# Two-layer hybrid trunk with gating, recurrence, attention and gated convolutional feed-forward blocks

A Trainium2 kernel in Tile, and a series of changes to it. Each change is traced through the code, then its result is given.

The kernel keeps five residual token tiles `ys` in SBUF and in its main products multiplies with operands split into `F32R` high and low parts, three matmuls per product, accumulated in PSUM. Most weights are loaded on the sync queue through `rpool`, split by ScalarE and GpSimd into `wpool` pairs, prefetched by `pump` and handed out by `take`. `project` adds gated products into `ys`, and a `Norm` normalises each tile and turns it into the transposed `h` of the next sub-layer, with zeroed columns 128:130, or, in the last norm, writes it to `o_y`. The later modulation vectors and the scaled residual update run as generators in `back`, which `tick` advances between the main steps. Tracked accesses to each tile, together with the slots of each pool, order the engines.

## The inputs

The reference program's inputs, by name, type and shape:

~~~text
x_prompt: float32 [1, 128, 1024]
x_sample: float32 [1, 512, 1024]
cache_mla_ckv: float32 [1, 1, 256, 256]
cache_mla_krope: float32 [1, 1, 256, 32]
state_rglru: float32 [1, 1, 2, 512]
c: float32 [1, 1024]
c_ctx: float32 [1024]
w_mod: float32 [2, 1024, 6144]
b_mod: float32 [2, 6144]
ln1_g: float32 [2, 1024]
ln1_b: float32 [2, 1024]
ln2_g: float32 [2, 1024]
ln2_b: float32 [2, 1024]
even_w_in: float32 [1, 1024, 1536]
even_w_s: float32 [1, 4, 128, 128]
even_b_s: float32 [1, 4, 128]
even_w_pool: float32 [1, 4, 128, 128]
even_pool_scale: float32 [1, 512]
even_w_out: float32 [1, 1024, 1024]
odd_w_in: float32 [1, 1024, 1696]
rg_conv_w: float32 [1, 4, 512]
rg_conv_b: float32 [1, 512]
rg_w_a: float32 [1, 2, 8, 64, 64]
rg_b_a: float32 [1, 2, 512]
rg_w_x: float32 [1, 2, 8, 64, 64]
rg_b_x: float32 [1, 2, 512]
rg_lam: float32 [1, 2, 512]
mla_q_g: float32 [1, 384]
mla_kv_g: float32 [1, 256]
mla_w_uq: float32 [1, 384, 8, 96]
mla_w_uk: float32 [1, 256, 8, 64]
mla_w_uv: float32 [1, 256, 8, 64]
odd_w_out: float32 [1, 1024, 1024]
ffn_w_up: float32 [2, 1024, 5632]
ffn_conv_w: float32 [2, 3, 5632]
ffn_conv_b: float32 [2, 5632]
ffn_w_down: float32 [2, 2816, 1024]
~~~

## The kernel

This version passes the check below. Parts that the changes do not touch are left out, as marked.

~~~python
import math
from contextlib import ExitStack
import numpy as np
import concourse.bass as bass
import concourse.tile as tile
from concourse import mybir
from concourse.masks import make_identity
from concourse._compat import with_exitstack
F32 = mybir.dt.float32
F32R = mybir.dt.float32r
I32 = mybir.dt.int32
AF = mybir.ActivationFunctionType
ALU = mybir.AluOpType
AX = mybir.AxisListType
PSUM = bass.MemoryType.PSUM
DRAM = bass.MemoryType.DRAM
D = 1024
T = 642
LAT0 = 130
G = ((0, 258, 254), (258, 384, 512))
Z0 = 254
TOK = (0, 130, 258, 386, 514)
DFF = 2816
NP = 22
PIECES = (0, 4, 8, 12, 16, 18, 22)
ALPHA = math.sqrt(2.0)
LN_EPS = 1e-5
RMS_EPS = 1e-6
ATTN_SCALE = 1.0 / math.sqrt(96.0)
MAGIC = float(0x5F3759DF)
V_FFN, V_PS, V_CW, V_CB, V_BA, V_BX, V_LAM, V_H0, V_QG, V_C, V_BM, V_LN, V_B0, V_N = 0, 352, 356, 372, 376, 384, 392, 400, 408, 411, 427, 523, 587, 603
def stream(i):
    return 0 if i == 0 else 1
@with_exitstack
def tile_hybrid_trunk(ctx, tc, xT, x, vecs, tabs, wm0, wm1, wmT, crow, grow, lnrow, bs, w_u, w_v, w_p, w_s, w_pool, w_eo,
                      w_xr, w_gr, w_qkv, w_rg, w_uq, w_uk, w_uv, w_oo, ckvT, krT, w_up, w_dn,
                      o_y, o_ckv, o_kr, o_st):
    nc = tc.nc
    dve, act, pe, pool, sp = nc.vector, nc.scalar, nc.tensor, nc.gpsimd, nc.sync
    cpool = ctx.enter_context(tc.tile_pool(name="cpool", bufs=1))
    spool = ctx.enter_context(tc.tile_pool(name="spool", bufs=18))
    ypool = ctx.enter_context(tc.tile_pool(name="ypool", bufs=5))
    wpool = ctx.enter_context(tc.tile_pool(name="wpool", bufs=12))
    rpool = ctx.enter_context(tc.tile_pool(name="rpool", bufs=4))
    tpool = ctx.enter_context(tc.tile_pool(name="tpool", bufs=6))
    mpool = ctx.enter_context(tc.tile_pool(name="mpool", bufs=12))
    vpool = ctx.enter_context(tc.tile_pool(name="vpool", bufs=2))
    psA = ctx.enter_context(tc.tile_pool(name="psA", bufs=2, space=PSUM))
    psB = ctx.enter_context(tc.tile_pool(name="psB", bufs=4, space=PSUM))
    dpool = ctx.enter_context(tc.tile_pool(name="dpool", bufs=1, space=DRAM))
    uid = [0]
    def nm(s):
        uid[0] += 1
        return f"{s}_{uid[0]}"
    def S(shape, dt=F32):
        return spool.tile(shape, dt, tag="s", name=nm("s"))
    def W(shape, dt=F32):
        return wpool.tile(shape, dt, tag="w", name=nm("w"))
    def R(shape):
        return rpool.tile(shape, F32, tag="r", name=nm("r"))
    def Tm(shape, dt=F32):
        return tpool.tile(shape, dt, tag="t", name=nm("t"))
    def M(shape, dt=F32):
        return mpool.tile(shape, dt, tag="m", name=nm("m"))
    def Y(shape):
        return ypool.tile(shape, F32, tag="y", name=nm("y"))
    def V(shape):
        return vpool.tile(shape, F32, tag="v", name=nm("v"))
    def A():
        return psA.tile([128, 1024], F32, tag="A", name=nm("A"))
    def B():
        return psB.tile([128, 512], F32, tag="B", name=nm("B"))
    def f(ap):
        return ap.bitcast(F32)
    def split(hi, lo, src, hi_eng, lo_eng):
        if hi_eng is act:
            act.copy(hi, src)
        else:
            hi_eng.tensor_copy(hi, src)
        lo_eng.tensor_tensor(lo, src, f(hi), ALU.subtract)
    queue = []
    ready = []
    loaded = []
    hold = [2]
    def want(src, shape, scale=None):
        queue.append((src, shape, scale))
    def load():
        src, shape, scale = queue.pop(0)
        raw = R(shape)
        sp.dma_start(raw, src)
        loaded.append((raw, shape, scale))
    def prep():
        if not loaded:
            load()
        raw, shape, scale = loaded.pop(0)
        if scale is not None:
            dve.tensor_scalar(raw, raw, scale, ATTN_SCALE, ALU.mult, ALU.mult)
        hi, lo = W(shape, F32R), W(shape, F32R)
        split(hi, lo, raw, act, pool)
        ready.append((hi, lo))
    def pump():
        while len(ready) < 6 - hold[0] and (queue or loaded):
            if len(loaded) < 2 and queue:
                load()
            prep()
        while len(loaded) < 2 and queue:
            load()
    def take():
        if not ready:
            prep()
        u = ready.pop(0)
        return u
    def mm3(out, terms):
        n = len(terms)
        for i, (ah, al, bh, bl) in enumerate(terms):
            pe.matmul(out, ah, bh, start=i == 0, stop=False)
            pe.matmul(out, ah, bl, start=False, stop=False)
            pe.matmul(out, al, bh, start=False, stop=i == n - 1)
    def rsqrt(v, n):
        i = M([128, n], I32)
        r = M([128, n])
        t = M([128, n])
        dve.tensor_scalar(i, v.bitcast(I32), 1, None, ALU.logical_shift_right)
        dve.tensor_scalar(r.bitcast(I32), i, -1.0, MAGIC, ALU.mult, ALU.add)
        for _ in range(3):
            dve.tensor_tensor(t, r, r, ALU.mult)
            dve.tensor_tensor(t, t, v, ALU.mult)
            dve.tensor_scalar(t, t, -0.5, 1.5, ALU.mult, ALU.add)
            dve.tensor_tensor(r, r, t, ALU.mult)
        return r
    back = []
    def tick(n=1):
        for _ in range(n):
            while back:
                try:
                    next(back[0])
                    break
                except StopIteration:
                    back.pop(0)
    def drain(k=0):
        while len(back) > k:
            tick()
    vec = cpool.tile([128, V_N], F32, name="vec")
    sp.dma_start(vec, vecs)
    ident = cpool.tile([128, 128], F32, name="ident")
    make_identity(nc, ident)
    tab = cpool.tile([128, 192], F32, name="tab")
    sc32 = cpool.tile([128, 8, 32], F32, name="sc32")
    pool.memset(sc32, 0.0)
    act.activation(sc32[:, :, 0:2], vec[:, V_C:V_C + 16].rearrange("p (k s) -> p k s", s=2), AF.Silu)
    mc = [cpool.tile([128, 6, 2, 8], F32, name=f"mc{l}") for l in range(2)]
    scr = [[dpool.tile([2, D], F32, name=f"scr{l}_{i}") for i in range(6)] for l in range(2)]
    SA1, SB1, SG1, SA2, SB2, SG2 = range(6)
    def lnc(l, j):
        o = V_LN + (l * 4 + j) * 8
        return vec[:, o:o + 8].unsqueeze(1).to_broadcast([128, 2, 8])
    def bmc(l, m):
        o = V_BM + (l * 6 + m) * 8
        return vec[:, o:o + 8].unsqueeze(1).to_broadcast([128, 2, 8])
    def rows_out(l, items):
        n = len(items)
        ps = B()
        col = M([128, n, 2, 8])
        for q, (i, ap) in enumerate(items):
            dve.tensor_copy(col[:, q], ap)
        pe.transpose(ps[:16 * n, :128], col.rearrange("p n s k -> p (n s k)"), ident)
        row = Tm([16 * n, 128])
        act.copy(row, ps[:16 * n, :128])
        for q, (i, ap) in enumerate(items):
            sp.dma_start(scr[l][i].rearrange("s (k f) -> (s k) f", f=128), row[16 * q:16 * q + 16, :])
    def finish_a(l):
        a, b, s = M([128, 2, 8]), M([128, 2, 8]), M([128, 2, 8])
        m = mc[l]
        dve.tensor_scalar(s, m[:, 1], 1.0, None, ALU.add)
        dve.tensor_tensor(a, s, lnc(l - 1, 2), ALU.mult)
        dve.tensor_tensor(b, s, lnc(l - 1, 3), ALU.mult)
        dve.tensor_tensor(b, b, m[:, 0], ALU.add)
        rows_out(l, [(SA1, a), (SB1, b)])
    def finish_b(l):
        a, b, s = M([128, 2, 8]), M([128, 2, 8]), M([128, 2, 8])
        m = mc[l]
        dve.tensor_scalar(s, m[:, 4], 1.0, None, ALU.add)
        dve.tensor_tensor(a, s, lnc(l, 0), ALU.mult)
        dve.tensor_tensor(b, s, lnc(l, 1), ALU.mult)
        dve.tensor_tensor(b, b, m[:, 3], ALU.add)
        rows_out(l, [(SA2, a), (SB2, b)])
    def mod_cols(l, m, k, cb):
        raw = R([128, D])
        sp.dma_start(raw, wmT[l, m * 8 + k])
        junk = Tm([128, D], mybir.dt.bfloat16)
        for s in range(2):
            dve.scalar_tensor_tensor(junk, raw, 1.0, cb[s], ALU.mult, ALU.mult, accum_out=mc[l][:, m, s, k:k + 1])
    def add_bm(l, m):
        dve.tensor_tensor(mc[l][:, m], mc[l][:, m], bmc(l, m), ALU.add)
    def mod_vec(l, ms, cb):
        for m in ms:
            for k in range(8):
                mod_cols(l, m, k, cb)
                yield
            add_bm(l, m)
            if m == 1:
                finish_a(l)
            elif m == (3, 4)[l]:
                finish_b(l)
            elif m == 2:
                rows_out(l, [(SG1, mc[l][:, 2])])
            elif m == 5:
                rows_out(l, [(SG2, mc[l][:, 5])])
            yield
    def mod_pe(l, ms):
        ps = B()
        for k in range(8):
            for h in range(2):
                raw = R([128, 2, 512])
                sp.dma_start(raw, wm1[k, h])
                for jj in range(2):
                    j = 2 * h + jj
                    pe.matmul(ps[32 * j:32 * j + 32, :], sc32[:, k, :], raw[:, jj, :],
                              start=k == 0, stop=k == 7, tile_position=(0, 32 * j))
            yield
        r = Tm([128, 512])
        act.copy(r, ps)
        yield
        pt = B()
        for b in range(4):
            pe.transpose(pt[:, b * 128:(b + 1) * 128], r[:, b * 128:(b + 1) * 128], ident)
        p4 = pt.rearrange("p (m h r) -> p m h r", m=2, h=2)
        for q, m in enumerate(ms):
            for h in range(2):
                dve.tensor_copy(mc[l][:, m, :, h::2],
# ... lines 231 to 233 left out
        yield
    def bc_load(src):
        t = S([128, D])
        sp.dma_start(t, src.to_broadcast([128, D]))
        return t
    def mod_bc(l, i):
        return [bc_load(scr[l][i][s:s + 1]) for s in range(2)]
    def ln_row(l, j):
        return bc_load(lnrow[:, (l * 4 + j) * D:(l * 4 + j + 1) * D])
    def new_h():
        hi = [S([128, 2, T], F32R) for _ in range(4)]
        lo = [S([128, 2, T], F32R) for _ in range(4)]
        return hi, lo
    def pad_h(h):
        for t in h[0] + h[1]:
            pool.memset(f(t[:, :, 128:130]), 0.0)
    def to_h(h, i, ht, half):
        hi, lo = h
        c = slice(TOK[i], TOK[i] + 128)
        ps = B()
        for k in range(4):
            pe.transpose(ps[:, k * 128:(k + 1) * 128], ht[half][:, k * 128:(k + 1) * 128], ident)
        p4 = ps.rearrange("p (k t) -> p k t", k=4)
        for b in range(2):
            s = half * 2 + b
            split(hi[s][:, :, c], lo[s][:, :, c], p4[:, 2 * b:2 * b + 2, :], act, dve)
    def hk(h, k, sl):
        return h[0][k // 2][:, k % 2, sl], h[1][k // 2][:, k % 2, sl]
    def group(u, h, out, g):
        s, n, c = G[g]
        mm3(out[:, c:c + n],
            [(u[0][:, k * 128:(k + 1) * 128], u[1][:, k * 128:(k + 1) * 128], *hk(h, k, slice(s, s + n))) for k in range(8)])
    def ntile(u, h, out):
        group(u, h, out, 0)
        group(u, h, out, 1)
    ys = [None] * 5
    class Norm:
        def __init__(self, l, j, nxt):
            self.l, self.j, self.nxt = l, j, nxt
            self.ht = [None] * 5
            if nxt is None:
                self.gb = [ln_row(l, j), ln_row(l, j + 1)]
            else:
                self.ab, self.bb = mod_bc(nxt[0], nxt[1]), mod_bc(nxt[0], nxt[1] + 1)
                self.h = new_h()
                self.padded = False
        def chain(self, i, last):
            y = ys[i]
            st = M([128, 12])
            mv = M([128, 2])
            for half in range(2):
                dve.bn_stats(st[:, half * 6:half * 6 + 6], y[:, half * 512:half * 512 + 512])
            dve.bn_aggr(mv, st)
            ve = M([128, 1])
            dve.tensor_scalar(ve, mv[:, 1:2], LN_EPS, None, ALU.add)
            r = rsqrt(ve, 1)
            nb = M([128, 1])
            if self.nxt is None:
                a, b = self.gb
            else:
                a, b = self.ab[stream(i)], self.bb[stream(i)]
            if last or self.nxt is None:
                ht = [Tm([128, 512]), Tm([128, 512])]
                for half in range(2):
                    sl = slice(half * 512, half * 512 + 512)
                    dve.scalar_tensor_tensor(ht[half], y[:, sl], mv[:, 0:1], a[:, sl], ALU.subtract, ALU.mult)
                    dve.scalar_tensor_tensor(ht[half], ht[half], r, b[:, sl], ALU.mult, ALU.add)
                    if self.nxt is None:
                        sp.dma_start(o_y[i][:, sl], ht[half])
            if self.nxt is not None:
                dve.scalar_tensor_tensor(nb, mv[:, 0:1], -1.0, r, ALU.mult, ALU.mult)
                act.activation(y, y, AF.Identity, bias=nb, scale=r)
                if not last:
                    ht = [Tm([128, 512]), Tm([128, 512])]
                    for half in range(2):
                        sl = slice(half * 512, half * 512 + 512)
                        dve.tensor_tensor(ht[half], y[:, sl], a[:, sl], ALU.mult)
                        pool.tensor_tensor(ht[half], ht[half], b[:, sl], ALU.add)
            self.ht[i] = ht
        def turn(self, i):
            if i == 0:
                pad_h(self.h)
            for half in range(2):
                to_h(self.h, i, self.ht[i], half)
        def lazy(self):
            agb = [ln_row(self.l, self.j), ln_row(self.l, self.j + 1)]
            yield
            yield
            for t in agb:
                act.mul(t, t, ALPHA)
                yield
            for i in range(5):
                for t, op in zip(agb, (ALU.mult, ALU.add)):
                    pool.tensor_tensor(ys[i], ys[i], t, op)
                    yield
    def accumulate(i, half, ps, gate, eng):
        sl = slice(half * 512, half * 512 + 512)
        t = Tm([128, 512])
        dve.tensor_tensor(t, ps, gate[stream(i)][:, sl], ALU.mult)
        eng.tensor_tensor(ys[i][:, sl], ys[i][:, sl], t, ALU.add)
    def project(src, ks, wu, gate, norm=None, nxt=None):
        for i in range(5):
            c = slice(TOK[i], TOK[i] + 128)
            last = norm is not None and i == 4
            for half in range(2):
                sl = slice(half * 512, half * 512 + 512)
                ps = B()
                mm3(ps, [(src[0][k // 2][:, k % 2, c], src[1][k // 2][:, k % 2, c], wu[n][0][:, sl], wu[n][1][:, sl])
                         for n, k in enumerate(ks)])
                accumulate(i, half, ps, gate, dve if last and half else pool)
            if norm is None:
                tick(2)
                continue
            if norm.nxt is not None and i >= 2:
                norm.turn(i - 2)
            norm.chain(i, last)
        if nxt is not None:
            next(nxt)
            norm.turn(3)
            next(nxt)
            norm.turn(4)
    def ffn(l, h):
        def plan():
            prev = None
            for q in range(len(PIECES) - 1):
                a, b = PIECES[q], PIECES[q + 1]
                for p in range(a, b):
                    yield ("up", p)
                if prev:
                    for p in range(*prev):
                        yield ("dn", p)
                prev = (a, b)
            for p in range(*prev):
                yield ("dn", p)
        for kind, p in plan():
            if kind == "up":
                want(w_up[l, 2 * p], [128, D])
                want(w_up[l, 2 * p + 1], [128, D])
            else:
                want(w_dn[l, p], [128, D])
        def conv(ps, p, gv):
            z = ps[:, Z0:Z0 + T]
            t = Tm([128, T])
            o = V_FFN + ((l * NP + p) * 2 + gv) * 4
            w0, w1, w2, cb = (vec[:, o + q:o + q + 1] for q in range(4))
            act.activation(t, z, AF.Identity, bias=cb, scale=w1)
            dve.scalar_tensor_tensor(t[:, 1:], z[:, :T - 1], w0, t[:, 1:], ALU.mult, ALU.add)
            dve.scalar_tensor_tensor(t[:, :T - 1], z[:, 1:], w2, t[:, :T - 1], ALU.mult, ALU.add)
            return t
        gate = []
        piece = [None]
        def finish(p, tg, tv):
            act.activation(tg, tg, AF.Silu)
            dve.tensor_tensor(tv, tv, tg, ALU.mult)
            gh, gl, a = piece[0]
            q = p - a
            split(gh[q // 2][:, q % 2, :], gl[q // 2][:, q % 2, :], tv, act, dve)
        def new_piece(q):
            a, b = PIECES[q], PIECES[q + 1]
            nb = (b - a + 1) // 2
            piece[0] = ([S([128, 2, T], F32R) for _ in range(nb)], [S([128, 2, T], F32R) for _ in range(nb)], a)
        def first():
            us = [take(), take()]
            ps = [A(), A()]
            group(us[0], h, ps[0], 0)
            yield
            group(us[1], h, ps[1], 0)
            yield
            new_piece(0)
            ts_ = []
            for gv in range(2):
                group(us[gv], h, ps[gv], 1)
                ts_.append(conv(ps[gv], 0, gv))
            finish(0, *ts_)
            gate.extend(mod_bc(l, SG2))
        def up(q):
            a, b = PIECES[q], PIECES[q + 1]
            if q:
                new_piece(q)
            for p in range(max(a, 1), b):
                t2 = []
                for gv in range(2):
                    hold[0] = 2
                    u = take()
                    pump()
                    ps = A()
                    ntile(u, h, ps)
                    t2.append(conv(ps, p, gv))
                    tick()
                finish(p, *t2)
            return piece[0]
        def down(q, g, norm=None, nxt=None):
            a, b = PIECES[q], PIECES[q + 1]
            hold[0] = 6
            wu = [take() for _ in range(a, b)]
            hold[0] = 4
            pump()
            project(g, range(b - a), wu, gate, norm, nxt)
        def rest(make_norm, nxt_sub):
            prev = None
            n = len(PIECES) - 1
            for q in range(n):
                g = up(q)
                if prev is not None:
                    down(*prev)
                prev = (q, g)
            drain()
            norm = make_norm()
            nxt = nxt_sub(norm.h) if nxt_sub else None
            down(*prev, norm, nxt and nxt.start)
            if nxt is not None:
                next(nxt.start, None)
                back.append(norm.lazy())
            return nxt
        return first(), rest
    class Sub:
        def __init__(self, start, rest):
            self.start, self.rest = start, rest
    def out_proj(wo, ycat, gate_idx, make_norm, nxt_sub):
        gate = mod_bc(*gate_idx)
        for half in range(2):
            hold[0] = 6
            wu = [take() for _ in range(4)]
            hold[0] = 4
            pump()
            if half == 0:
                project(ycat, range(4), wu, gate)
            else:
                drain()
                norm = make_norm()
                nxt = nxt_sub(norm.h)
                pump()
                project(ycat, range(4, 8), wu, gate, norm, nxt.start)
                next(nxt.start, None)
                back.append(norm.lazy())
        return nxt
    def even_first():
        want(w_v[0], [128, 2, 512])
        want(w_u[0], [128, D])
        want(w_u[1], [128, D])
        for k in range(1, 4):
            want(w_v[k], [128, 2, 512])
        for n in range(2, 4):
            want(w_u[n], [128, D])
        for n in range(4):
            want(w_p[n], [128, D])
        for k in range(8):
# ... lines 481 to 483 left out
        def load_j(j):
            ts_ = [S([128, 2, 512]) for _ in range(4)]
            for q in range(4):
                sp.dma_start(ts_[q], wm0[j, q])
            wj.append(ts_)
        def load_x(b):
            t = S([128, 2, T])
            sp.dma_start(t, xT[b])
            xs.append(t)
        load_j(0)
# ... lines 494 to 501 left out
        prep()
        load_x(3)
        prep()
        sp.dma_start(tab, tabs)
        vu = [None] * 4
        vu[0], u0, u1 = take(), take(), take()
        for k in range(1, 4):
            vu[k] = take()
        bm1 = cpool.tile([128, 16], F32, name="bm1")
        dve.tensor_scalar(bm1, vec[:, V_B0:V_B0 + 16], 1.0, None, ALU.add)
        m0 = cpool.tile([128, 2, 4, 4], F32, name="m0")
        h = new_h()
        pad_h(h)
        psu = [A(), A()]
        psv = [B(), B()]
        def mod(j):
            ps = B()
            for k in range(8):
                g = k % 4
                pe.matmul(ps[32 * g:32 * g + 32, :], sc32[:, k, :], wj[j][k // 2][:, k % 2, :],
                          start=k < 4, stop=k >= 4, tile_position=(0, 32 * g))
            r = Tm([128, 512])
            act.copy(r, ps)
            return r
        def turn(j, r):
            pt = B()
            for b in range(4):
                pe.transpose(pt[:, b * 128:(b + 1) * 128], r[:, b * 128:(b + 1) * 128], ident)
            p4 = pt.rearrange("p (b g s) -> p s b g", b=4, s=32)
            for s in range(2):
                dve.tensor_reduce(m0[:, s, j, :], p4[:, s], AX.X, ALU.add)
                dve.tensor_tensor(m0[:, s, j, 0:2], m0[:, s, j, 0:2], vec[:, V_B0 + 4 * j:V_B0 + 4 * j + 2], ALU.add)
                dve.tensor_tensor(m0[:, s, j, 2:4], m0[:, s, j, 2:4], bm1[:, 4 * j + 2:4 * j + 4], ALU.add)
            for q in range(2):
                hi, lo = h[0][j][:, q, :], h[1][j][:, q, :]
                t = Tm([128, T])
                pool.memset(t[:, 128:130], 0.0)
                for s, (a, b) in enumerate(((0, 128), (LAT0, T))):
                    sh, sc = m0[:, s, j, q:q + 1], m0[:, s, j, 2 + q:3 + q]
                    act.activation(hi[:, a:b], xs[j][:, q, a:b], AF.Identity, bias=sh, scale=sc)
                    dve.tensor_scalar(t[:, a:b], xs[j][:, q, a:b], sc, sh, ALU.mult, ALU.add)
                dve.tensor_tensor(lo, t, f(hi), ALU.subtract)
        def products(k):
            for n, u in enumerate((u0, u1)):
                w = (u[0][:, k * 128:(k + 1) * 128], u[1][:, k * 128:(k + 1) * 128])
                for (s, m, c) in G:
                    part(psu[n][:, c:c + m], w, hk(h, k, slice(s, s + m)), k)
            for i in range(2):
                w = (vu[k // 2][0][:, k % 2, :], vu[k // 2][1][:, k % 2, :])
                part(psv[i], hk(h, k, slice(TOK[i], TOK[i] + 128)), w, k)
        def part(out, a, b, k):
            pe.matmul(out, a[0], b[0], start=k == 0, stop=False)
            pe.matmul(out, a[0], b[1], start=False, stop=False)
            pe.matmul(out, a[1], b[0], start=False, stop=k == 7)
        r = mod(0)
        turn(0, r)
        for j in range(1, 4):
            r = mod(j)
            products(2 * j - 2)
            products(2 * j - 1)
            turn(j, r)
        products(6)
        products(7)
        return h, vu, psu, psv
    def even_mixer(make_norm, nxt_sub):
# ... lines 567 to 569 left out
        def v_chain(i, ps):
            v = vt[i // 2][:, i % 2, :]
            act.activation(v, ps, AF.Gelu_apprx_tanh)
            st = M([128, 6])
            mv = M([128, 2])
            dve.bn_stats(st, v)
            dve.bn_aggr(mv, st)
            ve = M([128, 1])
            dve.tensor_scalar(ve, mv[:, 1:2], LN_EPS, None, ALU.add)
            r = rsqrt(ve, 1)
            dve.tensor_scalar(v, v, mv[:, 0:1], r, ALU.subtract, ALU.mult)
        def u_out(n, ps):
            act.activation(us[n // 2][:, n % 2, :], ps[:, Z0:Z0 + T], AF.Gelu_apprx_tanh)
# ... lines 583 to 586 left out
        bsb = S([128, 4, 128])
        sp.dma_start(bsb, bs.to_broadcast([128, 512]))
        wst = S([128, 4, 128])
        sp.dma_start(wst, w_s)
        back.append(mod_pe(0, (2, 4)))
        for i in range(2, 5):
            c = slice(TOK[i], TOK[i] + 128)
            ps = B()
            mm3(ps, [(*hk(h, k, c), vu[k // 2][0][:, k % 2, :], vu[k // 2][1][:, k % 2, :]) for k in range(8)])
            v_chain(i, ps)
        hold[0] = 2
        pump()
        cb = [V([128, D]) for _ in range(2)]
        for s, t in enumerate(cb):
            sp.dma_start(t, crow[s:s + 1].to_broadcast([128, D]))
            act.activation(t, t, AF.Silu)
        for n in range(2, 4):
            u = take()
            pump()
            ps = A()
            ntile(u, h, ps)
            u_out(n, ps)
            tick(2)
        back.append(mod_vec(0, (3,), cb))
        wp_raw = R([128, 4, 128])
        sp.dma_start(wp_raw, w_pool)
        wp = (W([128, 4, 128], F32R), W([128, 4, 128], F32R))
        split(wp[0], wp[1], wp_raw, act, pool)
        ycat = ([None] * 4, [None] * 4)
        def gating(n):
# ... lines 617 to 620 left out
            for i in range(5):
                c = Z0 + TOK[i]
                pe.matmul(ps[:, c:c + 128], vt[i // 2][:, i % 2, n * 128:(n + 1) * 128], wst[:, n, :], start=True, stop=True)
            t = Tm([128, T])
            pool.memset(t[:, 128:130], 0.0)
            dve.tensor_tensor(t[:, 0:128], ps[:, Z0:Z0 + 128], bsb[:, n, :], ALU.add)
            dve.tensor_tensor(t[:, LAT0:].rearrange("p (i t) -> p i t", i=4),
                              ps[:, Z0 + LAT0:Z0 + T].rearrange("p (i t) -> p i t", i=4),
                              bsb[:, n:n + 1, :].to_broadcast([128, 4, 128]), ALU.add)
            dve.tensor_tensor(t, t, us[n // 2][:, n % 2, :], ALU.mult)
            split(ycat[0][n // 2][:, n % 2, :], ycat[1][n // 2][:, n % 2, :], t, act, dve)
        PW = 672
        def pooled(n, ps):
            pb = Tm([128, PW])
            for (a, b) in ((0, 8), (136, 152), (664, 672)):
                pool.memset(pb[:, a:b], 0.0)
            act.copy(pb[:, 8:136], ps[:, Z0:Z0 + 128])
            act.copy(pb[:, 152:664], ps[:, Z0 + LAT0:Z0 + T])
            cur, a, b, d = pb, 0, PW, 1
            for step in range(n + 1):
                nx = Tm([128, PW])
                lo_, hi_ = (1, 0) if step == 0 else (d // 2, d // 2)
                a, b = a + lo_, b - hi_
                dve.tensor_tensor(nx[:, a:b], cur[:, a - lo_:b - lo_], cur[:, a + hi_:b + hi_], ALU.add)
# ... lines 645 to 658 left out
        def pool_out(n, qs):
            if n % 2 == 0:
                for t in ycat:
                    t[2 + n // 2] = S([128, 2, T], F32R)
            ps = A()
            for (s, m, c) in G:
                mm3(ps[:, c:c + m], [(wp[0][:, n, :], wp[1][:, n, :], qs[:, 0, s:s + m], qs[:, 1, s:s + m])])
            z = ps[:, Z0:Z0 + T]
            sc = vec[:, V_PS + n:V_PS + n + 1]
            yh, yl = ycat[0][2 + n // 2][:, n % 2, :], ycat[1][2 + n // 2][:, n % 2, :]
            act.activation(yh, z, AF.Identity, scale=sc)
            dve.scalar_tensor_tensor(yl, z, sc, f(yh), ALU.mult, ALU.subtract)
# ... lines 671 to 716 left out
    rg = cpool.tile([128, 24], F32, name="rg")
    hb = cpool.tile([128, 16], F32, name="hb")
    def rg_consts():
        s = softplus_neg(vec[:, V_LAM:V_LAM + 8])
        dve.tensor_scalar(rg[:, 0:8], s, -2.0, None, ALU.mult)
        dve.tensor_scalar(rg[:, 8:16], s, -4.0, None, ALU.mult)
        dve.tensor_scalar(hb, vec[:, V_BA:V_BA + 16], 0.5, None, ALU.mult)
    def odd_mixer(h):
# ... lines 725 to 743 left out
        stt = cpool.tile([128, 2, 4], F32, name="stt")
# ... lines 745 to 747 left out
        def conv(c, ps):
            z = ps[:, Z0:Z0 + T]
            xc = Tm([128, T])
            cw = [vec[:, V_CW + 4 * c + j:V_CW + 4 * c + j + 1] for j in range(4)]
            act.activation(xc, z, AF.Identity, bias=vec[:, V_CB + c:V_CB + c + 1], scale=cw[1])
            dve.scalar_tensor_tensor(xc[:, 1:], z[:, :T - 1], cw[0], xc[:, 1:], ALU.mult, ALU.add)
            dve.scalar_tensor_tensor(xc[:, :T - 1], z[:, 1:], cw[2], xc[:, :T - 1], ALU.mult, ALU.add)
            dve.scalar_tensor_tensor(xc[:, :T - 2], z[:, 2:], cw[3], xc[:, :T - 2], ALU.mult, ALU.add)
            xs = S([128, 2, T], F32R)
            split(xs[:, 0, :], xs[:, 1, :], xc, act, dve)
            xcs[c], xss[c] = xc, xs
        def first():
            us = [take(), take()]
            ps = [A(), A()]
            group(us[0], h, ps[0], 0)
            yield
            group(us[1], h, ps[1], 0)
            yield
            for c in range(2):
                group(us[c], h, ps[c], 1)
                conv(c, ps[c])
        def gates(c):
            gw = take()
            pump()
            tr, ti = S([128, 2, T]), S([128, 2, T])
            for d in range(2):
                for w in range(2):
                    ps = A()
                    for (s_, n_, c_) in G:
                        mm3(ps[:, c_:c_ + n_], [(gw[0][:, 2 * d + w, :], gw[1][:, 2 * d + w, :], xss[c][:, 0, s_:s_ + n_], xss[c][:, 1, s_:s_ + n_])])
                    b = hb[:, 8 * w + 4 * d + c:8 * w + 4 * d + c + 1]
                    act.activation((ti if w else tr)[:, d, :], ps[:, Z0:Z0 + T], AF.Tanh, bias=b, scale=0.5)
            back.append(rg_chain(c, xcs[c], tr, ti))
        def rg_chain(c, xc, tr, ti):
            th, m = S([128, 2, T]), S([128, 2, T])
            for d in range(2):
                k2 = rg[:, 4 * d + c:4 * d + c + 1]
                k4 = rg[:, 8 + 4 * d + c:8 + 4 * d + c + 1]
                act.activation(th[:, d, :], tr[:, d, :], AF.Tanh, bias=k2, scale=k2)
                act.activation(tr[:, d, :], tr[:, d, :], AF.Exp, bias=k4, scale=k4)
            yield
            dve.tensor_scalar(tr, tr, 0.5, 0.5, ALU.mult, ALU.add)
            dve.scalar_tensor_tensor(m, th, 1.0, tr, ALU.subtract, ALU.mult)
            yield
            dve.scalar_tensor_tensor(tr, m, 2.0, tr, ALU.add, ALU.mult)
# ... lines 793 to 795 left out
            dve.scalar_tensor_tensor(m, th, 1.0, tr, ALU.add, ALU.mult)
            act.activation(th, th, AF.Sqrt, scale=-1.0)
            pool.tensor_tensor(ti, ti, tr, ALU.mult)
            pool.memset(m[:, :, 128:130], 0.0)
            yield
            pool.tensor_tensor(ti, ti, th, ALU.mult)
            pool.memset(ti[:, :, 128:130], 0.0)
            pool.tensor_copy(ti[:, 0, 129:130], vec[:, V_H0 + c:V_H0 + c + 1])
            yield
            yield
            dve.tensor_tensor_scan(tr[:, 0, :], m[:, 0, :], ti[:, 0, :], 0.0, ALU.mult, ALU.add)
            dve.tensor_tensor_scan(tr[:, 1, ::-1], m[:, 1, ::-1], ti[:, 1, ::-1], vec[:, V_H0 + 4 + c:V_H0 + 5 + c], ALU.mult, ALU.add)
            yield
            pool.tensor_copy(stt[:, 0, c:c + 1], tr[:, 0, 127:128])
            pool.tensor_copy(stt[:, 1, c:c + 1], tr[:, 1, 0:1])
            if c % 2 == 0:
                hsum.append(S([128, 2, T]))
            dve.tensor_tensor(hsum[c // 2][:, c % 2, :], tr[:, 0, :], tr[:, 1, :], ALU.add)
            yield
        def rest(make_norm, nxt_sub):
            spill = dpool.tile([5, 128, D], F32, name="spill")
            drain()
            for i in range(5):
                sp.dma_start(spill[i], ys[i])
            kvgb = cpool.tile([128, 256], F32, name="kvgb")
            sp.dma_start(kvgb, grow.to_broadcast([128, 256]))
            for c in range(2, 4):
                hold[0] = 2
                u = take()
                pump()
                ps = A()
                ntile(u, h, ps)
                conv(c, ps)
                gates(c - 2)
                tick(2)
            krt = S([32, 896])
            sp.dma_start(krt[:, 128:384], krT)
            ckh = [W([128, 896], F32R) for _ in range(2)]
            ckl = [W([128, 896], F32R) for _ in range(2)]
            raw = R([128, 2, 256])
            sp.dma_start(raw, ckvT)
            for k in range(2):
                split(ckh[k][:, 128:384], ckl[k][:, 128:384], raw[:, k, :], act, pool)
            zs = [Y([128, 672]) for _ in range(5)]
            def qkv(g, i, qu):
                c = slice(TOK[i], TOK[i] + 128)
                ps = B()
                mm3(ps[:, :336], [(*hk(h, k, c), qu[k // 3][0][:, k % 3, :], qu[k // 3][1][:, k % 3, :]) for k in range(8)])
                act.copy(zs[i][:, g * 336:g * 336 + 336], ps[:, :336])
            def kv_chain(i):
                z = zs[i]
                ss = M([128, 1])
                jk = Tm([128, 256])
                act.activation(jk, z[:, 0:256], AF.Square, scale=1.0 / 16.0, accum_out=ss)
                dve.tensor_scalar(ss, ss, RMS_EPS, None, ALU.add)
                r = rsqrt(ss, 1)
                dve.scalar_tensor_tensor(z[:, 0:256], z[:, 0:256], r, kvgb, ALU.mult, ALU.mult)
                kr = z[:, 256:288]
                if i == 0:
                    sp.dma_start(o_ckv, z[:, 0:256])
                    sp.dma_start(o_kr, kr)
                else:
                    rope(kr, i - 1, 1)
            def kv_turn(i):
                z = zs[i]
                ps = B()
                for k in range(2):
                    pe.transpose(ps[:, k * 128:(k + 1) * 128], z[:, k * 128:k * 128 + 128], ident)
                pe.transpose(ps[:32, 256:384], z[:, 256:288], ident)
                ck = slice(0, 128) if i == 0 else slice(256 + 128 * i, 384 + 128 * i)
                for k in range(2):
                    split(ckh[k][:, ck], ckl[k][:, ck], ps[:, k * 128:(k + 1) * 128], act, dve)
                act.copy(krt[:, ck], ps[:32, 256:384])
            def q_chain(i):
                z = zs[i]
                ss = M([128, 1])
                jk = Tm([128, 384])
                act.activation(jk, z[:, 288:672], AF.Square, scale=1.0 / math.sqrt(384.0), accum_out=ss)
                dve.tensor_scalar(ss, ss, RMS_EPS, None, ALU.add)
                r = rsqrt(ss, 1)
                dve.tensor_scalar(z[:, 288:672], z[:, 288:672], r, None, ALU.mult)
            qlh = [None] * 2
            qll = [None] * 2
            def q_turn(i):
                z = zs[i]
                ps = B()
                for k in range(3):
                    pe.transpose(ps[:, k * 128:(k + 1) * 128], z[:, 288 + k * 128:416 + k * 128], ident)
                p3 = ps.rearrange("p (k t) -> p k t", t=128)
                cq = slice(i * 128, i * 128 + 128)
                split(qlh[0][:, :, cq], qll[0][:, :, cq], p3[:, 0:2, :], act, dve)
                split(qlh[1][:, :, cq], qll[1][:, :, cq], p3[:, 2:3, :], act, dve)
# ... lines 888 to 952 left out
            def kt_of(j, hh):
                return kts[hh][j % (1 + hh)]
            qTs = [None] * 4
            def front_q(j):
                hi, lo = S([96, 2, 640], F32R), S([96, 2, 640], F32R)
                for hh in range(2):
                    ps = A()
                    hd = 2 * j + hh
                    for i in range(5):
                        pe.transpose(ps[:96, i * 128:(i + 1) * 128], qt[i][:, hd * 96:(hd + 1) * 96], ident)
                    split(hi[:, hh, :], lo[:, hh, :], ps[:96, :640], act, dve)
                qTs[j] = (hi, lo)
            def front_k(j):
                ps = A()
                for (s_, n_) in ((0, 384), (384, 512)):
                    mm3(ps[:, 128 + s_:128 + s_ + n_],
                        [(uk[0][:, k, j * 128:(j + 1) * 128], uk[1][:, k, j * 128:(j + 1) * 128], ckh[k][:, s_:s_ + n_], ckl[k][:, s_:s_ + n_]) for k in range(2)])
                for hh in range(2):
                    kt = kt_of(j, hh)
                    split(kt[0][0:64, :], kt[1][0:64, :], ps[64 * hh:64 * hh + 64, 128:1024], act, dve)
            def score(j, hh, i, n0, n1, out):
                q = (qTs[j][0][:, hh, i * 128:(i + 1) * 128], qTs[j][1][:, hh, i * 128:(i + 1) * 128])
                kt = kt_of(j, hh)
                mm3(out, [(q[0], q[1], kt[0][:, n0:n1], kt[1][:, n0:n1])])
# ... lines 977 to 995 left out
            def pturn(i, p):
                t6 = S([128, 6, 128])
                for (a, b) in ((0, 1),) if i == 0 else ((0, 4), (4, 6)):
                    ps = B()
                    for k in range(a, b):
                        pe.transpose(ps[:, (k - a) * 128:(k - a + 1) * 128], p[:, k * 128:(k + 1) * 128], ident)
                    src = ps[:, :(b - a) * 128].rearrange("p (k t) -> p k t", t=128)
                    if a:
                        dve.tensor_copy(t6[:, a:b, :], src)
                    else:
                        act.copy(t6[:, a:b, :], src)
                return t6
# ... lines 1008 to 1028 left out
            ORDER = ((0, 0), (0, 1), (0, 2), (1, 0), (0, 3), (1, 1), (0, 4), (1, 2), (1, 3), (1, 4))
# ... lines 1030 to 1076 left out
    def sub(maker, *args):
        return lambda h: Sub(*maker(*args, h))
# ... lines 1079 to 1084 left out
_INS = ["xT", "x", "vecs", "tabs", "wm0", "wm1", "wmT", "crow", "grow", "lnrow", "bs", "w_u", "w_v", "w_p", "w_s", "w_pool", "w_eo",
        "w_xr", "w_gr", "w_qkv", "w_rg", "w_uq", "w_uk", "w_uv", "w_oo", "ckvT", "krT", "w_up", "w_dn"]
_OUTS = [("o_y", (5, 128, D)), ("o_ckv", (128, 256)), ("o_kr", (128, 32)), ("o_st", (128, 8))]
def _tables():
# ... lines 1089 to 1097 left out
    col = np.tile(np.arange(64, dtype=np.float32), 8)
# ... lines 1099 to 1102 left out
    def feat(v):
        v = v.reshape(-1, 128)
        return v.T
    def ntiles(w):
        k, n = w.shape
        return w.reshape(k // 128, 128, n // 128, 128).transpose(2, 1, 0, 3).reshape(n // 128, 128, k)
# ... lines 1109 to 1168 left out
def kernel(**inputs):
# ... lines 1170 to 1174 left out
    for name in _INS:
        a = np.ascontiguousarray(src[name])
        arrays[f"in_{name}_dram"] = a
        args.append(nc.dram_tensor(f"in_{name}_dram", a.shape, mybir.dt.from_np(a.dtype), kind="ExternalInput").ap())
    for name, shape in _OUTS:
        args.append(nc.dram_tensor(name, shape, F32, kind="ExternalOutput").ap())
# ... lines 1181 to 1188 left out
~~~

## The check

Each version is built for the chip and then run in the instruction-level simulator with its race detector on. The run must end, and the outputs must be finite and agree with the reference within bounds. A version can fail by a data race (a PSUM bank conflict among them), a semaphore race, a deadlock, NaN or inf, wrong values, a read of memory that it has not written, or a refusal by the build. The simulator fills memory that was never written with NaN and refuses most reads of bytes that still belong to an earlier tile. Tile gives a tile its slot at its first write; tiles of one tag take their slots in the order in which the code first writes them, while other ready work may be reordered; a deadlock over slots is found when the kernel is built.

## Change 1, to the kernel above

~~~diff
--- before.py
+++ after.py
@@ -200,7 +200,7 @@
             add_bm(l, m)
             if m == 1:
                 finish_a(l)
-            elif m == (3, 4)[l]:
+            elif m == 4:
                 finish_b(l)
             elif m == 2:
                 rows_out(l, [(SG1, mc[l][:, 2])])
~~~

The change makes `mod_vec` call `finish_b(l)` after `m == 4` for both layers, where layer 0 previously called it after `m == 3`. Two things are to be checked: whether a call for layer 0 still reaches `finish_b(0)` before `mod_bc` reads `scr[0][SA2]` and `scr[0][SB2]`, and whether `mc[l][:, 3]` and `mc[l][:, 4]` are both complete wherever `finish_b` reads them.

Layer 0 gets its modulation parts 2, 3 and 4 from two generators in `even_mixer`: `mod_pe(0, (2, 4))` makes parts 2 and 4, and `mod_vec(0, (3,), cb)` makes part 3. In the kernel above `(3, 4)[l]` is 3 for layer 0, so the second generator calls `finish_b(0)` once part 3 is complete. There `rows_out(l, [(SA2, a), (SB2, b)])` writes both rows. With `elif m == 4:` the loop over `(3,)` matches no branch, and part 4 never passes through this test, because `mod_pe` makes it.

`scr[0][SA2]` and `scr[0][SB2]` therefore keep their fill. `mod_bc` reads them with `bc_load` for the `ab` and `bb` tiles of a `Norm`, and every element it reads is NaN. `chain` multiplies by `a` and adds `b`, so the NaN would pass into `h`.

As for the two inputs of `finish_b`, it reads `m[:, 4]` and `m[:, 3]`. Layer 1's trigger stays 4, since `(3, 4)[1]` is 4, so the edit does not move that call. For layer 0 the question falls away with the call. The missing rows make the computation nonfinite.

Verdict: it produces NaN or inf.

Result: the version produced NaN or inf.

~~~text
NonfiniteError: scr0_3_103 has 131072 nan elements, 100%
~~~

## Change 2, to the kernel above

~~~diff
--- before.py
+++ after.py
@@ -148,6 +148,9 @@
     sc32 = cpool.tile([128, 8, 32], F32, name="sc32")
     pool.memset(sc32, 0.0)
     act.activation(sc32[:, :, 0:2], vec[:, V_C:V_C + 16].rearrange("p (k s) -> p k s", s=2), AF.Silu)
+    eps = cpool.tile([128, 2], F32, name="eps")
+    pool.memset(eps[:, 0:1], LN_EPS)
+    pool.memset(eps[:, 1:2], -0.5)
     mc = [cpool.tile([128, 6, 2, 8], F32, name=f"mc{l}") for l in range(2)]
     scr = [[dpool.tile([2, D], F32, name=f"scr{l}_{i}") for i in range(6)] for l in range(2)]
     SA1, SB1, SG1, SA2, SB2, SG2 = range(6)
@@ -277,38 +280,32 @@
                 self.ab, self.bb = mod_bc(nxt[0], nxt[1]), mod_bc(nxt[0], nxt[1] + 1)
                 self.h = new_h()
                 self.padded = False
-        def chain(self, i, last):
+        def stats(self, i, sums):
             y = ys[i]
-            st = M([128, 12])
-            mv = M([128, 2])
+            b = M([128, 1])
+            dve.tensor_scalar(b, sums[0], sums[1], -1.0 / 32768.0, ALU.add, ALU.mult)
+            v, r, nb = M([128, 1]), M([128, 1]), M([128, 1])
+            jk = Tm([128, D], mybir.dt.bfloat16)
+            act.activation(jk, y, AF.Square, bias=b, scale=1.0 / 32.0, accum_out=v)
+            pool.tensor_tensor(v, v, eps[:, 0:1], ALU.add)
+            pool.tensor_tensor(r, v, eps[:, 1:2], ALU.pow)
+            dve.scalar_tensor_tensor(nb, b, 32.0, r, ALU.mult, ALU.mult)
             for half in range(2):
-                dve.bn_stats(st[:, half * 6:half * 6 + 6], y[:, half * 512:half * 512 + 512])
-            dve.bn_aggr(mv, st)
-            ve = M([128, 1])
-            dve.tensor_scalar(ve, mv[:, 1:2], LN_EPS, None, ALU.add)
-            r = rsqrt(ve, 1)
-            nb = M([128, 1])
+                sl = slice(half * 512, half * 512 + 512)
+                act.activation(y[:, sl], y[:, sl], AF.Identity, bias=nb, scale=r)
+        def affine(self, i, last):
+            y = ys[i]
             if self.nxt is None:
                 a, b = self.gb
             else:
                 a, b = self.ab[stream(i)], self.bb[stream(i)]
-            if last or self.nxt is None:
-                ht = [Tm([128, 512]), Tm([128, 512])]
-                for half in range(2):
-                    sl = slice(half * 512, half * 512 + 512)
-                    dve.scalar_tensor_tensor(ht[half], y[:, sl], mv[:, 0:1], a[:, sl], ALU.subtract, ALU.mult)
-                    dve.scalar_tensor_tensor(ht[half], ht[half], r, b[:, sl], ALU.mult, ALU.add)
-                    if self.nxt is None:
-                        sp.dma_start(o_y[i][:, sl], ht[half])
-            if self.nxt is not None:
-                dve.scalar_tensor_tensor(nb, mv[:, 0:1], -1.0, r, ALU.mult, ALU.mult)
-                act.activation(y, y, AF.Identity, bias=nb, scale=r)
-                if not last:
-                    ht = [Tm([128, 512]), Tm([128, 512])]
-                    for half in range(2):
-                        sl = slice(half * 512, half * 512 + 512)
-                        dve.tensor_tensor(ht[half], y[:, sl], a[:, sl], ALU.mult)
-                        pool.tensor_tensor(ht[half], ht[half], b[:, sl], ALU.add)
+            ht = [Tm([128, 512]), Tm([128, 512])]
+            for half in range(2):
+                sl = slice(half * 512, half * 512 + 512)
+                (dve if last or half else pool).tensor_tensor(ht[half], y[:, sl], a[:, sl], ALU.mult)
+                (dve if last else pool).tensor_tensor(ht[half], ht[half], b[:, sl], ALU.add)
+                if self.nxt is None:
+                    sp.dma_start(o_y[i][:, sl], ht[half])
             self.ht[i] = ht
         def turn(self, i):
             if i == 0:
@@ -326,27 +323,45 @@
                 for t, op in zip(agb, (ALU.mult, ALU.add)):
                     pool.tensor_tensor(ys[i], ys[i], t, op)
                     yield
-    def accumulate(i, half, ps, gate, eng):
+    pending = [None]
+    def residual(norm):
+        pending[0] = norm.lazy()
+        back.append(pending[0])
+    def settle():
+        if pending[0] is not None:
+            for _ in pending[0]:
+                pass
+            pending[0] = None
+    def accumulate(i, half, ps, gate, sums=None):
         sl = slice(half * 512, half * 512 + 512)
         t = Tm([128, 512])
         dve.tensor_tensor(t, ps, gate[stream(i)][:, sl], ALU.mult)
-        eng.tensor_tensor(ys[i][:, sl], ys[i][:, sl], t, ALU.add)
+        if sums is None:
+            pool.tensor_tensor(ys[i][:, sl], ys[i][:, sl], t, ALU.add)
+        else:
+            dve.scalar_tensor_tensor(ys[i][:, sl], t, 1.0, ys[i][:, sl], ALU.mult, ALU.add, accum_out=sums[half])
     def project(src, ks, wu, gate, norm=None, nxt=None):
+        settle()
         for i in range(5):
             c = slice(TOK[i], TOK[i] + 128)
             last = norm is not None and i == 4
+            sums = None if norm is None else [M([128, 1]), M([128, 1])]
             for half in range(2):
                 sl = slice(half * 512, half * 512 + 512)
                 ps = B()
                 mm3(ps, [(src[0][k // 2][:, k % 2, c], src[1][k // 2][:, k % 2, c], wu[n][0][:, sl], wu[n][1][:, sl])
                          for n, k in enumerate(ks)])
-                accumulate(i, half, ps, gate, dve if last and half else pool)
+                if half == 0 and norm is not None and i:
+                    norm.affine(i - 1, False)
+                accumulate(i, half, ps, gate, sums)
             if norm is None:
-                tick(2)
+                tick()
                 continue
             if norm.nxt is not None and i >= 2:
                 norm.turn(i - 2)
-            norm.chain(i, last)
+            norm.stats(i, sums)
+        if norm is not None:
+            norm.affine(4, True)
         if nxt is not None:
             next(nxt)
             norm.turn(3)
@@ -419,7 +434,7 @@
                     ps = A()
                     ntile(u, h, ps)
                     t2.append(conv(ps, p, gv))
-                    tick()
+                    tick(2 if gv and p % 2 else 1)
                 finish(p, *t2)
             return piece[0]
         def down(q, g, norm=None, nxt=None):
@@ -443,7 +458,7 @@
             down(*prev, norm, nxt and nxt.start)
             if nxt is not None:
                 next(nxt.start, None)
-                back.append(norm.lazy())
+                residual(norm)
             return nxt
         return first(), rest
     class Sub:
~~~

The change splits `chain` into `stats` and `affine`, takes row sums from `accumulate`, computes the inverse root with `ALU.pow`, and adds `residual` and `settle`. Two things are to be checked: whether every `lazy` update that `out_proj` appends to `back` is written before `project` next adds to `ys`, and whether six `tpool` slots cover the tiles of `affine`, `accumulate` and `stats` until `turn` reads `ht`.

`lazy` writes its last update on the 14th `next`: two steps for the row loads, two for `act.mul`, ten for `pool.tensor_tensor(ys[i], ys[i], t, op)`. In `out_proj`, `drain()` empties `back` before the norm is made, and `project` with a norm does not tick, so the appended generator is `back[0]`. The `ffn` that follows runs `up(0)` and `up(1)` before `down(0)`. Under `tick(2 if gv and p % 2 else 1)`, `p` from 1 to 3 gives 3 + 2 + 3 = 8 ticks and 4 to 7 gives 2 + 3 + 2 + 3 = 10. Eighteen exceeds 14, so all ten updates precede the first add in written order, and the tracked accesses to `ys[i]` keep it.

In `project`, iteration `i` first writes the `ht[i-1]` pair, then two `t` of `accumulate`. With the `ht[i-2]` pair that is six. Each `t` is freed by its own add and `jk` by its own `Square`. `norm.turn(i - 2)` stands ahead of `norm.stats(i, sums)`, so `jk` can take a freed slot. After the loop, `affine(4, True)` adds two tiles to the `ht[3]` pair. No slot waits for work written later.

Verdict: it passes the check.

Result: the version passed the check.

## Change 3, on top of change 2

~~~diff
--- before.py
+++ after.py
@@ -35,6 +35,7 @@
 def tile_hybrid_trunk(ctx, tc, xT, x, vecs, tabs, wm0, wm1, wmT, crow, grow, lnrow, bs, w_u, w_v, w_p, w_s, w_pool, w_eo,
                       w_xr, w_gr, w_qkv, w_rg, w_uq, w_uk, w_uv, w_oo, ckvT, krT, w_up, w_dn,
                       o_y, o_ckv, o_kr, o_st):
+    ctx.enter_context(tc.manual_schedule())
     nc = tc.nc
     dve, act, pe, pool, sp = nc.vector, nc.scalar, nc.tensor, nc.gpsimd, nc.sync
     cpool = ctx.enter_context(tc.tile_pool(name="cpool", bufs=1))
@@ -480,7 +481,7 @@
                 pump()
                 project(ycat, range(4, 8), wu, gate, norm, nxt.start)
                 next(nxt.start, None)
-                back.append(norm.lazy())
+                residual(norm)
         return nxt
     def even_first():
         want(w_v[0], [128, 2, 512])
@@ -830,6 +831,7 @@
         def rest(make_norm, nxt_sub):
             spill = dpool.tile([5, 128, D], F32, name="spill")
             drain()
+            settle()
             for i in range(5):
                 sp.dma_start(spill[i], ys[i])
             kvgb = cpool.tile([128, 256], F32, name="kvgb")
~~~

The change enters `tc.manual_schedule()`, registers the `lazy` generator of `out_proj` through `residual`, and calls `settle()` before the copy to `spill`. Two things are to be checked: whether `even_first` can, in written order, give `pad_h(h)` its `spool` slots beside `wj` and `xs`, and whether each `lazy` generator is exhausted before `project` adds to `ys`, `spill` copies it or `pending[0]` is replaced.

`spool` has 18 slots. `wj` takes 4 × 4 tiles and `xs` four; everything from `load_x(3)` down to the `return` of `even_first` is printed and holds no further load into `spool`, so these 20 precede `pad_h(h)`. TensorE frees `wj[0]` and `wj[1]` by running `mod(0)` and `mod(1)`, and 12 remain. The memsets of four `hi` and two `lo` tiles bring the count to 18; the third `lo` finds no slot.

The next release would be `wj[2]` in `mod(2)`, behind `products(0)` in TensorE's order. `products(0)` needs the first `lo`, written by `dve.tensor_tensor(lo, t, f(hi))`. That needs `pool.memset(t[:, 128:130], 0.0)`, which GpSimd keeps behind the stalled pad memset. `xs[0]` has VectorE reads for `q` = 1 behind that same subtraction. The circle is closed.

For the `lazy` generators, `settle()` is the first statement of `project` and precedes the copies to `spill`, and it iterates `pending[0]` to its end. Both `residual(norm)` calls follow a `project`, so the replaced entry is already `None`. This place holds, but the build stops in `even_first`.

Verdict: it deadlocks.

Result: the version deadlocked.

~~~text
DeadlockException: Deadlock detected!
Tile s_45_205 (needed by I-213, InstMemset from kernel.py::253) is waiting for a slot of tag 's' of pool 'spool' (bufs=18); all of that tag's slots are held by s_19_155, s_20_157, s_21_158, s_22_159, s_23_160, s_27_171, s_28_173, s_29_174, s_30_175, s_31_176, s_35_187, s_39_199, s_40_200, s_41_201, s_42_202, s_43_203, s_44_204, s_5_127.
If the tiles on a line above must be live at the same time, raise bufs= for their tag or give some of them another tag.
  line 1198, in kernel: with tile.TileContext(nc) as tc:
~~~

## Change 4, to the kernel above

~~~diff
--- before.py
+++ after.py
@@ -252,7 +252,8 @@
         c = slice(TOK[i], TOK[i] + 128)
         ps = B()
         for k in range(4):
-            pe.transpose(ps[:, k * 128:(k + 1) * 128], ht[half][:, k * 128:(k + 1) * 128], ident)
+            kk = half * 4 + k
+            pe.transpose(ps[:, k * 128:(k + 1) * 128], ht[:, kk * 128:(kk + 1) * 128], ident)
         p4 = ps.rearrange("p (k t) -> p k t", k=4)
         for b in range(2):
             s = half * 2 + b
@@ -276,7 +277,6 @@
             else:
                 self.ab, self.bb = mod_bc(nxt[0], nxt[1]), mod_bc(nxt[0], nxt[1] + 1)
                 self.h = new_h()
-                self.padded = False
         def chain(self, i, last):
             y = ys[i]
             st = M([128, 12])
@@ -293,28 +293,24 @@
             else:
                 a, b = self.ab[stream(i)], self.bb[stream(i)]
             if last or self.nxt is None:
-                ht = [Tm([128, 512]), Tm([128, 512])]
+                ht = W([128, D])
                 for half in range(2):
                     sl = slice(half * 512, half * 512 + 512)
-                    dve.scalar_tensor_tensor(ht[half], y[:, sl], mv[:, 0:1], a[:, sl], ALU.subtract, ALU.mult)
-                    dve.scalar_tensor_tensor(ht[half], ht[half], r, b[:, sl], ALU.mult, ALU.add)
+                    dve.scalar_tensor_tensor(ht[:, sl], y[:, sl], mv[:, 0:1], a[:, sl], ALU.subtract, ALU.mult)
+                    dve.scalar_tensor_tensor(ht[:, sl], ht[:, sl], r, b[:, sl], ALU.mult, ALU.add)
                     if self.nxt is None:
-                        sp.dma_start(o_y[i][:, sl], ht[half])
+                        sp.dma_start(o_y[i][:, sl], ht[:, sl])
             if self.nxt is not None:
                 dve.scalar_tensor_tensor(nb, mv[:, 0:1], -1.0, r, ALU.mult, ALU.mult)
                 act.activation(y, y, AF.Identity, bias=nb, scale=r)
                 if not last:
-                    ht = [Tm([128, 512]), Tm([128, 512])]
-                    for half in range(2):
-                        sl = slice(half * 512, half * 512 + 512)
-                        dve.tensor_tensor(ht[half], y[:, sl], a[:, sl], ALU.mult)
-                        pool.tensor_tensor(ht[half], ht[half], b[:, sl], ALU.add)
+                    ht = W([128, D])
+                    dve.tensor_tensor(ht, y, a, ALU.mult)
+                    pool.tensor_tensor(ht, ht, b, ALU.add)
             self.ht[i] = ht
-        def turn(self, i):
-            if i == 0:
-                pad_h(self.h)
-            for half in range(2):
-                to_h(self.h, i, self.ht[i], half)
+        def turn(self, i, half=None):
+            for hf in (0, 1) if half is None else (half,):
+                to_h(self.h, i, self.ht[i], hf)
         def lazy(self):
             agb = [ln_row(self.l, self.j), ln_row(self.l, self.j + 1)]
             yield
~~~

The change makes `ht` one full-width `W` tile instead of two `Tm` halves, indexes it so in `to_h`, and drops the `pad_h` call from `turn`. Two things are to be checked: whether columns 128:130 of each `Norm`'s `h` are written before `group` reads them, and whether `wpool` has a slot for each `ht` while `wu` and the prefetched `ready` pairs hold theirs.

`to_h` writes columns `TOK[i]` to `TOK[i] + 128`: 0:128, 130:258 and on, which skips 128:130. In the kernel above `turn` filled those two with `pad_h(self.h)`, now removed. `group` with `G[0]` reads columns 0 to 257, so a norm's `h` would feed unwritten values into its matmuls. That fault needs a run, and slots are settled earlier, when the kernel is built.

In the second half of `out_proj`, `wu` holds four pairs, 8 slots. `hold[0]` is 4, so once `nxt_sub(norm.h)` has queued weights, `pump()` makes two `ready` pairs, 4 slots. All 12 of `wpool` are taken when `chain(0)` needs one for `ht`. The `wu` pairs are read until iteration 4. The `ps = B()` of iteration 3 is first written after the two `B` tiles of `turn(0)`, written in iteration 2, and those transposes read `ht[0]`. The `ready` pairs go to `first`, whose opening `group` reads the columns that `turn(0)` fills. Every release waits for `ht[0]`, and `ht[0]` waits for a release: a deadlock.

Verdict: it deadlocks.

Result: the version deadlocked.

~~~text
DeadlockException: Deadlock detected!
Tile r_410_2268 (needed by I-2269, InstDMACopy from kernel.py::90) is waiting for a slot of tag 'r' of pool 'rpool' (bufs=4); all of that tag's slots are held by r_314_1686, r_315_1688, r_404_2256, r_407_2262.
Tile w_327_1749 (needed by I-1750, InstTensorTensor from kernel.py::308) is waiting for a slot of tag 'w' of pool 'wpool' (bufs=12); all of that tag's slots are held by w_247_1430, w_248_1431, w_250_1436, w_251_1437, w_292_1650, w_293_1651, w_294_1654, w_295_1655, w_309_1676, w_310_1677, w_312_1682, w_313_1683.
If the tiles on a line above must be live at the same time, raise bufs= for their tag or give some of them another tag.
  line 1177, in kernel: with tile.TileContext(nc) as tc:
~~~
